# A change to a kernel

A Trainium2 kernel in raw Bass. Each change is traced through the code before it is run; then its result is given, and at the end why.

## The inputs

From the reference program:

~~~python
D_MODEL = 1024
BATCH = 1
SEQ = 1024
DEPTH = 1
D_MIX = D_MODEL
D_SGU = D_MIX // 2
SGU_GROUPS = 4
SGU_GROUP_DIM = D_SGU // SGU_GROUPS
CHUNK = 128
N_HEADS = 8
HEAD_DIM = (D_MIX - D_SGU) // N_HEADS
N_KV_HEADS = 2
GQA_GROUP = N_HEADS // N_KV_HEADS
ROT_DIM = HEAD_DIM // 4
ROPE_THETA = 500000.0
IDX_HEADS = 8
IDX_DIM = 64
TOPK_MAX = 256
Q_BLOCK = 128
D_FF = 4 * D_MODEL
EPS = 1e-6
COL_SIZES = (D_SGU, D_SGU,
             N_HEADS * HEAD_DIM,
             N_KV_HEADS * HEAD_DIM,
             N_KV_HEADS * HEAD_DIM,
             IDX_HEADS * IDX_DIM,
             IDX_DIM,
             IDX_HEADS)
D_IN = sum(COL_SIZES)
_first_inputs = first_inputs
_narrow_inputs = first_inputs
RWKV_WIDTH = D_MODEL // 2
RWKV_HEAD = 64
RWKV_HEADS = RWKV_WIDTH // RWKV_HEAD
DECAY_LORA = 64
AAA_LORA = 64
GATE_LORA = 128
LNX_EPS = 64e-5
DECAY_SCALE = math.exp(-0.5)
SSM_WIDTH = D_MODEL // 2
SSM_GROUP = 16
SSM_GROUPS = SSM_WIDTH // SSM_GROUP
SSM_STATE = 64
def setup_inputs(seed=0):
    out = dict(first_inputs(seed))
    for name, value in second_inputs(seed + 1).items():
        if name != "x":
            out[name + "_2"] = value
    return out
def setup_inputs(seed=0):
    import zlib
    import numpy as np
    out = dict(_drawn_inputs(seed))
    spreads = {}
    factors = {}
    for name, (base, spread) in spreads.items():
        noise = np.random.default_rng([zlib.crc32(name.encode()), seed]).standard_normal(out[name].shape)
        drawn = base * np.exp(spread * noise) if base else spread * noise
        out[name] = __import__('jax').numpy.asarray(drawn.astype(out[name].dtype))
    for name, factor in factors.items():
        out[name] = (out[name] * factor).astype(out[name].dtype)
    return out
~~~

## The kernel

This version passes the check below. Parts that the changes do not touch are left out, as marked.

~~~python
from contextlib import ExitStack, nullcontext
import numpy as np
import concourse.bass as bass
from concourse import mybir
P = 128
S = 1024
D = 1024
HALF = 512
KT = D // P
NT = S // P
D_SGU = 512
HEADS = 8
# ... lines 13 to 15 left out
FT = D_FF // P
# ... lines 17 to 19 left out
SHIFT_TILES = 14
# ... lines 21 to 61 left out
        self.sem = nc.alloc_semaphore(name) if ctx is None else ctx.enter_context(nc.semaphore(name))
        self.n = 0
    def at(self, count):
        return self.n + count
class Share:
    def __init__(self, of, base, every=1):
        self.sem, self.of, self.base, self.every = of.sem, of, base, every
    def at(self, count):
        return self.of.n + self.base + self.every * count
class Core:
# ... lines 72 to 75 left out
        self.psum = ctx.enter_context(nc.psum_tensor("psum", [P, 8, HALF], F32))
# ... lines 77 to 79 left out
        self.mod = self.sbuf(ctx, "mod", [P, 48])
# ... lines 81 to 89 left out
        self.acc_free = self.flag("acc_free")
# ... lines 91 to 125 left out
    def stay_busy(self, pe, bank, times):
        for _ in range(times):
            pe.matmul(self.psum[:, bank, 0:P], self.const("ident"), self.const("ident"), start=True, stop=True)
# ... lines 129 to 133 left out
        at = COL_AT[name][0] + t
        return self.cols[:, at:at + n]
    def const(self, name):
        at, n = CONST_AT[name]
        return self.consts[:, at:at + n]
class Chain:
    def __init__(self, eng, of):
        self.eng, self.of, self.n = eng, of, of.n
    def step(self, ins):
        ins.then_inc(self.of.sem, 1)
        self.n += 1
        return self.n
    def wait(self, n=None):
        self.eng.wait_ge(self.of.sem, self.n if n is None else n)
# ... lines 148 to 151 left out
    sem, value = chain
# ... lines 153 to 169 left out
def rms_norm(nc, K, ctx, src, tiles, out, gain, bias=None, add=None, size=None, eps="eps",
             side=None, store=None):
    size = size or tiles * P
    with ExitStack() as ctx:
        sq = K.sbuf(ctx, "squares", [P, 2, S])
        odd = K.sbuf(ctx, "odd_squares", [P, S])
        root = K.sbuf(ctx, "root", [P, S])
# ... lines 177 to 277 left out
def opening(nc, K, x, of, cos, sin, room, w_val):
    LATER = 2 * KT
    FIRST_BY_PE, ALTERNATE = KT + 1, 3
    psum = K.psum
    with ExitStack() as ctx:
# ... lines 283 to 286 left out
        root, angle, turns, second = (room[:, n, :] for n in (4, 5, 6, 7))
# ... lines 288 to 297 left out
        _, after = K.turn_of_ring()
        by_pe = [s for s in range(FIRST_BY_PE, LATER) if (s - FIRST_BY_PE) % 2 == 0 or s > FIRST_BY_PE + 2 * (ALTERNATE - 1)]
        by_dve = [s for s in range(LATER) if s not in by_pe]
        at = {}
# ... lines 302 to 308 left out
        with nc.Block(no_gpsimd_drain=True) as block:
# ... lines 310 to 368 left out
            def _(dve):
                c = Chain(dve, K.dve_done)
                def add_slab(i):
# ... lines 372 to 377 left out
                    else:
                        dve.wait_ge(slab_added.sem, i)
                        ins = dve.scalar_tensor_tensor(out=to, in0=w, scalar=silu_c[:, k:k + 1], in1=to,
# ... lines 381 to 421 left out
                    act.wait_ge(K.dve_done.sem, at["mod"])
# ... lines 423 to 473 left out
def rotate_and_score(nc, K, x, parts, rot, cos, sin, packed, partner, score, val, w_idx, w_val, bits):
# ... lines 475 to 477 left out
    psum = K.psum
    used0, loaded0 = K.slab_used.n + RING, [f.n for f in K.slab_loaded]
    ahead, after = K.turn_of_ring()
# ... lines 481 to 485 left out
    with ExitStack() as ctx:
# ... lines 487 to 502 left out
        def wait_used(eng, t):
            eng.wait_ge(K.slab_used.sem, used0 + t + 1)
# ... lines 505 to 514 left out
        with nc.Block(no_gpsimd_drain=True) as block:
# ... lines 516 to 656 left out
            def _(dve):
# ... lines 658 to 677 left out
                def add_mod(q):
# ... lines 679 to 689 left out
                    else:
                        dve.wait_ge(mod_added.sem, mod_added.n + q)
                        ins = dve.scalar_tensor_tensor(out=to, in0=slab, scalar=weight, in1=to, op0=ALU.mult,
                                                       op1=ALU.add)
                    ins.then_inc(mod_added.sem, 1)
                def add_head(i):
# ... lines 696 to 703 left out
                    else:
                        dve.wait_ge(score_added, i)
                        ins = dve.scalar_tensor_tensor(out=to, in0=relu(i), scalar=w, in1=to, op0=ALU.mult, op1=ALU.add)
# ... lines 707 to 742 left out
def select_and_gate(nc, K, parts, merged, score, bits, rot, found, cos, sin, packed):
    high, low = parts
    zu = merged[:, 0:4, :]
    TILES = len(SCORED)
# ... lines 747 to 752 left out
    ahead, after = K.turn_of_ring()
    assert ahead
    with ExitStack() as ctx:
# ... lines 756 to 765 left out
        count = K.sbuf(ctx, "count", [P, TILES])
# ... lines 767 to 769 left out
        step = ints("step_bits", [P, 31, TILES])
# ... lines 771 to 791 left out
        with nc.Block(no_gpsimd_drain=True) as block:
# ... lines 793 to 953 left out
            def _(pool):
# ... lines 955 to 988 left out
                def rotate_last(part):
                    rows, other = packed[turned_rows, :], partner[turned_rows, :]
                    if part == 0:
                        pool.wait_ge(rows_packed, 6 * 16 * len(LAST_ROTATED))
                        ins = pool.tensor_tensor(out=rows, in0=rows, in1=cos[turned_rows, :], op=ALU.mult)
                    elif part == 1:
                        ins = pool.tensor_tensor(out=other, in0=other, in1=sin[turned_rows, :], op=ALU.mult)
                    else:
                        pool.wait_ge(rotated, 2)
                        ins = pool.tensor_tensor(out=rows, in0=rows, in1=other, op=ALU.subtract)
# ... lines 999 to 1032 left out
            def _(dve):
# ... lines 1034 to 1075 left out
                def add_mod_bias():
# ... lines 1077 to 1081 left out
                    for first, gain in ((16, "g_post_mix"), (40, "g_post_ffn")):
                        ins = dve.tensor_tensor(out=K.mod[:, first:first + 8], in0=K.mod[:, first:first + 8],
# ... lines 1084 to 1108 left out
                for i in range(31):
# ... lines 1110 to 1116 left out
                    taken = c.step(dve.scalar_tensor_tensor(out=take[:, ours], in0=count[:, ours], scalar=TOPK - 0.5,
# ... lines 1118 to 1121 left out
                    added = add_bit(ours, bit, taken)
# ... lines 1123 to 1151 left out
def attend(nc, K, rot, val, never, found, out, gated):
# ... lines 1153 to 1165 left out
    def due(at, first, every):
        a, rest = divmod(at - first, every)
# ... lines 1168 to 1174 left out
        count, need = K.sbuf(ctx, "count", [P, 1]), K.sbuf(ctx, "ties_needed", [P, 1])
# ... lines 1176 to 1189 left out
        psum = K.psum
# ... lines 1191 to 1468 left out
def mix_and_ffn(nc, K, x_twin, room_twin, hid_twin, weights, x_from, w_up, w_down, gain, bias, first, x_dram, kept, out=None, shared_block=None):
    OUTS, MIX, PAIRS, STEPS = 4, 2 * KT, FT // 2, 56
    SLOTS, REC = 6, 7 * HALF
    x_kept, p1_kept_dram, hid_dram, s2_dram = kept
    ahead, after = K.turn_of_ring()
    assert ahead
    halves = (slice(0, HALF), slice(HALF, S))
    (x, x_operand), (room, room_operand), (hid_b, hid_operand) = x_twin, room_twin, hid_twin
    psum = K.psum
    ones = K.const("ones")
    used0, loaded0 = K.slab_used.n + RING, [f.n for f in K.slab_loaded]
    def plain(at):
        return at.bitcast(F32)
    def tiles(buf, i, n=1):
        return buf[:, i * HALF:(i + n) * HALF]
    if first:
        SQUARES = [("POOL", KT), ("DVE", KT), ("DVE", OUTS), ("DVE", OUTS), ("DVE", OUTS), ("POOL", KT), ("DVE", OUTS - 1),
                   ("PE", 1), ("PE", KT)]
        X2_0, X2_1, Y_0A, Y_1A, Y_1B, X3_1, Y_0E, Y_0L, X3_0 = range(9)
# ... lines 1488 to 1490 left out
    begin, takers, counts = [], [], {"PE": 0, "DVE": 0}
# ... lines 1492 to 1500 left out
    X3_0_SUMS = counts["PE"] - KT
# ... lines 1502 to 1514 left out
    w_landed, tiles_by, w_adds_by = [], [], []
# ... lines 1516 to 1519 left out
    made = [0]
    with ExitStack() as ctx:
# ... lines 1522 to 1525 left out
        pair_high, pair_low = pairs_operand[:, 0:KT * HALF], pairs_operand[:, KT * HALF:2 * KT * HALF]
        source = [(pair_high, pair_low), (late_operand[:, 0:KT * HALF], late_operand[:, KT * HALF:2 * KT * HALF])]
        flat_x, flat_r = (at[:].rearrange("p t s -> p (t s)") for at in (x, room))
        flat_x_operand, flat_r_operand = (at[:].rearrange("p t s -> p (t s)") for at in (x_operand, room_operand))
# ... lines 1530 to 1536 left out
        acc_down, tmp_down = flat_r[:, 6 * HALF:7 * HALF], flat_r[:, 7 * HALF:8 * HALF]
        root_o_down, root_x_down, acc_early = parts[:, 0:2 * HALF], parts[:, 2 * HALF:4 * HALF], parts[:, 4 * HALF:5 * HALF]
# ... lines 1539 to 1558 left out
        (w_rounded, w_split, pair_rounded, pair_split) = K.slab_high, K.slab_split, K.tile_high, K.tile_split
# ... lines 1560 to 1567 left out
        later_x_stored = K.shared_flag("ffn_later_x_stored")
# ... lines 1569 to 1572 left out
        SLABS, OPERANDS = MIX + PAIRS + 1, MIX + KT
# ... lines 1574 to 1579 left out
        tile_ended = Share(product, len(order))
# ... lines 1581 to 1590 left out
        added0 = added.n + (0 if first else MIX)
        def wait(eng, of, count):
            eng.wait_ge(of.sem, of.at(count))
# ... lines 1594 to 1606 left out
        def wait_used(eng, n):
            if n < MIX:
                eng.wait_ge(K.slab_used.sem, used0 + n + 1)
            elif n == MIX:
                wait_product(eng, "p1", 0)
            else:
                wait_product(eng, "p2", n - MIX - 1)
        def wait_taken(eng, j):
            who, count = takers[j]
            wait(eng, {"PE": sq_summed, "DVE": acc_added}[who], count)
        def sq_at(j):
            if first and j < begin[Y_0A]:
                return tiles(flat_r, 8 + j % 2)
            if first and begin[X3_1] <= j < begin[Y_0E]:
                return tiles(pairs, 8 + j - begin[X3_1])
            return sq_down[j % 4]
        def taken_first(j):
# ... lines 1624 to 1627 left out
            deep = 2 if first and j < begin[Y_0A] else 4
# ... lines 1629 to 1639 left out
        def residual(h, t):
            return x[:, t, halves[h]]
        NORMED, AHEAD = OPERANDS + 5 + STEPS, SLABS + 2 * PAIRS + STEPS
        def next_high(h, t):
            return x_operand[:, t, halves[h]]
        def next_low(h, t):
# ... lines 1646 to 1653 stand in the diff
                def load(n):
                    slot = n % RING
                    wait(sp, w_split, n - RING + 1)
# ... lines 1657 to 1664 left out
                def keep_x(h):
                    if first:
                        wait(sp, added, KT * (h + 1))
                    else:
                        wait(sp, added, KT * (h + 1))
                    sp.dma_start(x_kept[:, :, halves[h]], x[:, :, halves[h]]).then_inc(x_stored.sem, 16)
# ... lines 1671 to 1781 left out
                for n in range(STEPS):
                    if 4 <= n + 3 < STEPS:
                        load_w(n + 3)
                    if n + 4 < STEPS:
# ... lines 1786 to 1791 left out
                    if n == 54 and not first:
                        for t in range(OUTS):
# ... lines 1794 to 1806 stand in the diff
                        wait(sp, scaled, t + 1)
                        sp.dma_start(out[:, t, halves[1]], tiles(written[1], t)).then_inc(K.store_done.sem, 16)
                    for t in range(KT):
                        wait(sp, scaled, KT + t + 1)
                        sp.dma_start(out[:, t, halves[0]], tiles(written[0], t)).then_inc(K.store_done.sem, 16)
                    wait(sp, K.store_done, 32 * KT)
            @block.tensor
            def _(pe):
                def sum_of(bank, of, begins=True, ends=True):
                    return pe.matmul(psum[:, bank, :], ones, of, start=begins, stop=ends)
                def mix(half, t, inside=None):
                    i = half * KT + t
                    wait(pe, w_split, i + 1)
                    if i >= 3:
                        wait(pe, mix_squared if first else added, i - 2)
                    for k in range(KT):
                        if t == 0:
                            wait(pe, pair_split, half * KT + k + 1)
# ... lines 1825 to 1832 left out
                def mix_first_two():
# ... lines 1834 to 1836 left out
                    def terms_of_high(i, ks, w, opens=False):
                        for k in ks:
                            if i == 0 and opens:
                                wait(pe, pair_rounded, k + 1)
                            term(i, k, w, high, start=opens and k == 0)
                    def terms_of_low(i, ks):
                        for k in ks:
                            if i == 0:
                                wait(pe, pair_split, k + 1)
# ... lines 1846 to 1865 left out
                def sum_joined(bank, of, count):
                    wait(pe, squares_joined, count)
                    sum_of(bank, of).then_inc(sq_summed.sem, 1)
# ... lines 1869 to 1871 left out
                def sum_squares(bank, group, begins=True, idle=0):
                    many = SQUARES[group][1]
                    for i in range(many):
                        j = begin[group] + i
                        K.stay_busy(pe, 4, idle)
                        wait(pe, sq_made, j + 1)
                        sum_of(bank, sq_at(j), begins=begins and i == 0, ends=i == many - 1).then_inc(sq_summed.sem, 1)
# ... lines 1879 to 1884 left out
                def early(what, m):
                    w_at, k0, slab = (HALF, 0, m) if what == "p1" else (0, KT // 2, m + 1)
                    w = w_high(slab), w_low(slab)
                    for k in range(OUTS):
                        if what == "p1" and m == 0:
                            pe.wait_ge(pair_split.sem, split0 + k + 1)
                        if what == "p2" and m == 0:
                            pe.wait_ge(pair_split.sem, split0 + OUTS + k + 1)
# ... lines 1893 to 1903 left out
                def down(what, n, u):
                    whi, wlo, hhi, hlo = sets[n % 2]
                    last = steps[n + 1][0] != what if n + 1 < STEPS else True
                    if what == "p65":
                        for slot, base, opens in ((1, 0, False), (0, OUTS, u == 0)):
                            for t in range(OUTS):
                                if slot == 0 and u == 0:
                                    wait(pe, c_added, t + 1)
                                pass_over(psum[:, base + t, :], (whi, wlo), slot * HALF + t * P, (hhi, hlo), slot, opens,
                                          u == PAIRS - 1, slot == 1).then_inc(tile_ended.sem, 1)
                        return
# ... lines 1915 to 1920 stand in the diff
                            wait(pe, y_kept, 2 * OUTS + t + 1)
                        if what == "p3" and u == 0:
# ... lines 1923 to 1926 left out
                        mm.then_inc(tile_ended.sem, 1)
                K.stay_busy(pe, 0, 2)
                mix_first_two()
                for i in range(2, MIX):
                    if i == KT:
                        mix(1, 0, lambda: sum_given(0))
                    elif first and i == 13:
                        mix(1, i - KT, lambda: sum_joined(0, tiles(o, 0), KT - 1))
# ... lines 1935 to 1972 left out
                for n, (what, u) in enumerate(steps):
# ... lines 1974 to 1983 left out
                    if n == 51:
                        wait(pe, c_added, 3 * OUTS)
# ... lines 1986 to 1997 stand in the diff
                def square(j, of):
                    if taken_first(j) is not None:
                        wait_taken(act, taken_first(j))
                    act.activation(sq_at(j), of, ACT.Square).then_inc(sq_made.sem, 1)
                logs = []
                def load_log_table(n):
                    act.activation(K.silu_c[:, n:n + 1], K.col("eps"), ACT.Ln)
                def log_of(to, bank):
                    logs.append(to)
                    act.activation(to, psum[:, bank, :], ACT.Ln, scale=1.0 / D, bias=K.col("eps")).then_inc(log_made.sem, 1)
                def root_of(to):
                    wait(act, log_made, len(logs))
                    act.activation(to, to, ACT.Exp, scale=-0.5).then_inc(root_made.sem, 1)
                def root(which):
                    log_of(*which)
                    root_of(which[0])
                def round_normed(h, t, count):
                    wait(act, h_made, 2 * KT + count + 1)
                    act.activation(next_high(h, t), hid_b[:, 2 * t + h, :], ACT.Copy).then_inc(pair_rounded.sem, 1)
                def round_source(half, k):
                    act.activation(tiles(source[half][0], k), room[:, k, halves[half]], ACT.Copy).then_inc(pair_rounded.sem, 1)
# ... lines 2019 to 2023 left out
                def square_output(i):
# ... lines 2025 to 2031 left out
                    else:
                        wait(act, added, i + 1)
                        of = residual(half, t)
                    act.activation(tiles(stage, i % 2), of, ACT.Square).then_inc(mix_squared.sem, 1)
                def square_first_x(t):
                    act.wait_ge(added.sem, added0 + t + 1)
                    act.activation(tiles(o, t), residual(0, t), ACT.Square).then_inc(sq_made.sem, 1)
# ... lines 2039 to 2242 left out
                for n in range(STEPS):
# ... lines 2244 to 2256 left out
                    if 43 <= n < 47:
# ... lines 2258 to 2262 left out
                        square(begin[Y_1A] + t, tiles(y22, t) if first else residual(1, OUTS + t))
                    if n == 49:
                        for t in range(OUTS):
                            wait(act, c_added, 2 * OUTS + t + 1)
                            square(begin[Y_1B] + t, tiles(y12, t) if first else residual(1, t))
                    if n == 50:
                        load_log_table(3)
                    if n == 51:
                        wait(act, summed, 4 if first else 3)
                        root(((root_o_down if first else root_x_down)[:, halves[1]], 4))
                    if first and n >= 52:
                        for t in {52: (0,), 53: (1, 2), 54: (3, 4), 55: (5, 6, 7)}[n]:
                            square_x(X3_1, 1, t, 2 * KT + t + 1)
                if first:
                    for t in range(OUTS):
                        wait(act, tile_ended, tiles_by[STEPS - 2] + t + 1)
# ... lines 2279 to 2297 stand in the diff
                        round_normed(0, t, KT + t)
                else:
                    for t in range(OUTS):
                        wait(act, c_added, 3 * OUTS + t + 1)
                        square(begin[Y_0E] + t, residual(0, OUTS + t))
                        if t == 1:
                            load_log_table(2)
                    wait(act, sq_summed, counts["PE"])
                    root((root_x_down[:, halves[0]], 6))
            @block.gpsimd
            def _(pool):
# ... lines 2309 to 2326 left out
                def join_squares(group, of, before):
                    for t in range(1, KT):
                        wait(pool, sq_made, begin[group] + t + 1)
# ... lines 2330 to 2335 stand in the diff
                    if m < PAIRS:
                        store_p1(m)
# ... lines 2338 to 2340 left out
                    store_record(i)
                for k in range(PAIRS):
# ... lines 2343 to 2348 stand in the diff
                    return dve.tensor_tensor(out=low, in0=of, in1=plain(high), op=ALU.subtract)
                def split_w(n):
# ... lines 2351 to 2355 left out
                def rest_of_w(n):
                    wait(dve, w_rounded, n + 1)
                    rest(w_high(n), w_low(n), K.ring[:, n % RING, :]).then_inc(w_split.sem, 1)
                def wait_root(count):
                    wait(dve, root_made, count)
# ... lines 2361 to 2364 left out
                def step(ins):
                    made[0] += 1
                    ins.then_inc(tmp_made.sem, 1)
                def add_scaled(h, t, of, column, count, tmp, root_o, op=ALU.add):
# ... lines 2369 to 2371 left out
                    wait(dve, tmp_made, made[0])
                    to = residual(h, t)
                    dve.tensor_tensor(out=to, in0=to, in1=tmp, op=op).then_inc(added.sem, 1)
                    last_read[:] = [added, added0 - added.n + count + 1]
                def add_square(group, i, to, opens):
                    j = begin[group] + i
                    wait(dve, sq_made, j + 1)
                    if opens:
                        dve.tensor_copy(to, sq_at(j)).then_inc(acc_added.sem, 1)
                    else:
                        wait(dve, acc_added, takers[j][1] - 1)
                        dve.tensor_tensor(out=to, in0=to, in1=sq_at(j), op=ALU.add).then_inc(acc_added.sem, 1)
                def rest_of_source(half, k):
                    high, low = source[half]
                    wait(dve, pair_rounded, half * KT + k + 1)
                    rest(tiles(high, k), tiles(low, k), room[:, k, halves[half]]).then_inc(pair_split.sem, 1)
# ... lines 2388 to 2417 left out
                def rest_of_first_h(k):
# ... lines 2419 to 2421 left out
                    if bias is None:
                        ins = dve.tensor_tensor(out=low, in0=of, in1=high, op=ALU.subtract)
                    else:
                        ins = dve.scalar_tensor_tensor(out=low, in0=of, scalar=bias(k), in1=high, op0=ALU.add, op1=ALU.subtract)
# ... lines 2426 to 2430 left out
                def make_term(of, a, b, sign=None):
                    if sign is None:
                        ins = dve.tensor_tensor(out=wide(of[2]), in0=a, in1=b, op=ALU.subtract)
                    else:
                        ins = dve.scalar_tensor_tensor(out=wide(of[2]), in0=a, scalar=-1.0, in1=b, op0=ALU.mult, op1=ALU.subtract)
# ... lines 2436 to 2512 left out
                def output_of(h, t):
                    if h == 0 and t >= OUTS:
                        return psum[:, t - OUTS, :]
                    return tiles((y11, (y12, y22)[t // OUTS])[h], t % OUTS)
                def add_second(h, t, count):
                    add_scaled(h, t, output_of(h, t), 40, count, tmp_down, root_o_down, ALU.add if t < OUTS else ALU.subtract)
# ... lines 2519 to 2629 left out
                for n in range(STEPS):
# ... lines 2631 to 2670 left out
                    if n == 49:
                        for t in range(OUTS):
                            add_square(Y_1B, t, acc_down, False)
# ... lines 2674 to 2677 left out
                    if first and n >= 51:
                        for t in {51: (0,), 52: (1, 2), 53: (3, 4), 54: (5, 6), 55: (7,)}[n]:
                            add_second(1, t, 2 * KT + t)
# ... lines 2681 to 2685 left out
                    if n + 2 < STEPS:
                        add_down_weights(n + 2)
                if first:
                    def normed(half, t):
# ... lines 2690 to 2721 stand in the diff
                        add_output(residual(0, OUTS + t), residual(0, OUTS + t), t, ALU.subtract)
                        if 1 <= t <= 2:
                            add_square(Y_0E, t - 1, acc_early, False)
                    wait(dve, dw_split, STEPS)
# ... lines 2726 to 2728 left out
    for f, many in ((w_rounded, AHEAD + (2 if first else 0)), (w_split, AHEAD + (2 if first else 0)),
                    (pair_rounded, NORMED + (2 * KT if first else 0)), (pair_split, NORMED + (2 * KT if first else 0)),
                    (product, len(order) + tiles_by[-1]), (kept_by_act, 3 * PAIRS + 3 * OUTS), (relus_done, 4 * PAIRS),
                    (hidden_made, 4 * PAIRS), (h_made, (4 if first else 2) * KT), (h_shifted, 2 * KT if first else 0), (t_made, 4), (x_stored, 32),
                    (w_added_up, 3 * PAIRS + w_adds_by[-1]), (seeded, PAIRS), (c_made, 2 * PAIRS + (3 if first else 4) * OUTS), (t_hid, 3 * PAIRS),
                    (early_added, 0 if first else 3 * OUTS),
# ... lines 2735 to 2741 stand in the diff
        f.n += many
    for n in range(SLABS):
        K.slab_loaded[n % RING].n += 16 if n < MIX else 32
# ... lines 2745 to 2748 left out
    for b, f in enumerate(weights_in):
        f.n += (16 * PAIRS if b < 2 else 0) + w_landed[max(range(b, STEPS, 3))]
    for b, f in enumerate(hidden_in):
        f.n += 16 * (PAIRS // 2) + 16 * len(range(b, STEPS, 4))
    if not first:
        K.store_done.n += 32 * KT
    return ahead_of_next
# ... lines 2756 to 2764 left out
def shift_and_features(nc, K, h, parts, parts_dram, decay_dram, gate_dram, mag, s5_dram, w_ahead, block):
# ... lines 2766 to 2768 left out
    N = SHIFT_TILES + GATE_TILES
    psum = K.psum
    used0, loaded0 = K.slab_used.n + RING, [f.n for f in K.slab_loaded]
    high0, split0, tile0 = K.slab_high.n - 2, K.slab_split.n - 2, K.tile_split.n - 2 * KT
    free0, mixed0, load0 = K.acc_free.n + 2, K.posted.n + 2, K.load_done.n
    pe_sem, act_sem, dve_sem = K.pe_done.sem, K.act_done.sem, K.dve_done.sem
# ... lines 2775 to 2780 stand in the diff
    for j in range(WT):
        PE_EVENTS += [("rates", j, 0)] + ([("bonus", j - 1)] if j else []) + [("rates", j, 1), ("sums", j)]
# ... lines 2783 to 2796 left out
    with ExitStack() as ctx:
# ... lines 2798 to 2808 left out
        M, B = SSM_TILES, BLOCK
        dt, are, small, em, theta, turns, cos, sin, half, t0, t1, nr, ar, ai, rden, cr, ci = (
            buf(n, (P, M)) for n in (
                "dt", "are", "dt_are", "expm1", "theta", "theta_turns", "cos_theta", "sin_theta", "sin_half", "s5_t0",
                "s5_t1", "nr", "abar_re", "abar_im", "rden", "coef_re", "coef_im"))
# ... lines 2814 to 2822 left out
        rest = flat[:, 2 * M * P + 2 * M * PW * 16:]
# ... lines 2824 to 2834 left out
        made = {}
# ... lines 2836 to 2852 left out
        def at(g):
            return slice(g * HALF, (g + 1) * HALF)
        def rkv(j, g):
            base = 1 + 3 * (j % 2)
            return [zm[:, base + i, at(g)] for i in range(3)]
# ... lines 2858 to 2864 stand in the diff
            eng.wait_ge(K.posted.sem, mixed0 + n + 1)
        def steps_of(n):
            j, i = (n - 4) // 3, (n - 4) % 3
            return (j, i) if n >= 4 and j < WT else (None, None)
        with nullcontext():
            @block.vector
            def _(dve):
                c = Chain(dve, K.dve_done)
                def done(event, ins):
                    assert c.step(ins) == dve_at[event]
# ... lines 2875 to 2881 stand in the diff
                    t, to = SHIFT_ORDER[n], zm[:, room_of(n), 1:S]
                    dve.wait_ge(K.acc_free.sem, free0 + n + 1)
# ... lines 2884 to 2899 left out
                    done(("before", j, g), dve.tensor_tensor(out=tmp[:, g, :], in0=run[:, g, :], in1=rate[:, g, :],
                                                             op=ALU.subtract))
# ... lines 2902 to 3117 left out
            def _(sp):
# ... lines 3119 to 3177 left out
                for n in range(N):
# ... lines 3179 to 3190 left out
                    if n >= SHIFT_TILES:
                        t = n - SHIFT_TILES
                        sp.wait_ge(K.acc_free.sem, free0 + n + 1)
# ... lines 3194 to 3199 left out
                    if n == 25:
                        sp.wait_ge(dve_sem, made["q"])
# ... lines 3202 to 3206 left out
                    if n == N - 1:
                        sp.wait_ge(dve_sem, made["table"])
# ... lines 3209 to 3215 left out
                sp.wait_ge(decay_stored.sem, decay_stored.n + 32 * WT)
            @block.tensor
            def _(pe):
# ... lines 3219 to 3228 stand in the diff
                        cols = slice(k * P, (k + 1) * P)
                        for m, (w, x) in enumerate(((w_high, high), (w_high, low), (w_low, high))):
# ... lines 3231 to 3234 left out
                def part_of_half(n, g, k):
                    cols = slice(k * P, (k + 1) * P)
                    whi, wlo = w_ahead[n]
# ... lines 3238 to 3240 left out
                    if g == 0 and k == KT - 1:
                        mm.then_inc(K.slab_used.sem, 1)
                def first_two():
# ... lines 3244 to 3249 stand in the diff
                            if k:
                                part_of_half(1, g, k - 1)
                def gate_lora(j, g):
# ... lines 3253 to 3255 left out
                    c.step(pe.matmul(psum[:, bank, :], up[:, 1, j * P:(j + 1) * P], zm[:, 4, at(g)], start=True, stop=True))
                def rates(j, g):
# ... lines 3258 to 3261 left out
                    c.step(pe.matmul(psum[:, 5, :], up[64:128, 0, cols], zm[64:128, 0, at(g)], start=True, stop=True))
# ... lines 3263 to 3276 left out
                def turn_win(o):
                    pe.wait_ge(dve_sem, made["win", o])
# ... lines 3279 to 3284 left out
                def lags(g):
                    pe.wait_ge(dve_sem, made["q"])
# ... lines 3287 to 3294 left out
                for n in range(N):
# ... lines 3296 to 3300 left out
                    if n in (25, 26):
                        lags(n - 25)
# ... lines 3303 to 3308 stand in the diff
                                gate_lora(j, g)
                    j, i = (n - 3) // 3, (n - 3) % 3
# ... lines 3311 to 3320 left out
            def _(act):
                c = Chain(act, K.act_done)
                def done(event, ins):
                    assert c.step(ins) == act_at[event]
                def keep(n):
                    wait_used(act, n)
                    if n < SHIFT_TILES:
# ... lines 3328 to 3333 left out
                        act.activation(zm[:, room_of(n), :], banks(n), ACT.Identity, scale=one_less[:, t:t + 1]) \
                            .then_inc(K.acc_free.sem, 1)
                    else:
# ... lines 3337 to 3343 left out
                        act.activation(stage(t), banks(n), ACT.Sigmoid).then_inc(K.acc_free.sem, 1)
# ... lines 3345 to 3360 left out
                    act.wait_ge(dve_sem, dve_at["before", j, g])
# ... lines 3362 to 3439 left out
def rwkv_chunks(nc, K, parts_dram, con, decay, y, bonus, gate, room, more_room, u_tokens, u_dram, block, w_parts):
    H, LEVELS = HEADS, 4
    TURNS = 4
    with ExitStack() as ctx:
# ... lines 3444 to 3485 left out
        idle = buf("idle", (P, 3))
        log_of_eps = buf("log_of_eps", (P, 1))
        psum = K.psum
# ... lines 3489 to 3513 left out
        with nullcontext():
# ... lines 3515 to 3788 left out
            def _(act):
# ... lines 3790 to 3839 left out
                def load_log_table():
                    act.activation(log_of_eps[:], K.col("lnx_eps"), ACT.Ln)
# ... lines 3842 to 3888 left out
            def _(dve):
# ... lines 3890 to 3953 left out
                def make_rho(n):
                    dve.wait_ge(maps_ready, n + 1)
                    for c in range(2):
                        ins = dve.tensor_tensor(out=rho[:, c], in0=bank_heads(4 + c, P)[:, :, 0:CH],
                                                in1=parts[:, n % 2, RHO, :, chunk(c)], op=ALU.add)
                    ins.then_inc(rho_made, 1)
                def make_y(n):
                    dve.wait_ge(inside_copied, 2 * n + 2)
                    dve.wait_ge(y_ready, n + 1)
                    for c in range(2):
                        at = y[:, :, n * P + c * CH:n * P + (c + 1) * CH]
                        ins = dve.tensor_tensor(out=at, in0=bank_heads(5)[:, c * WT:(c + 1) * WT, :], in1=at, op=ALU.add)
                    ins.then_inc(y_made, 1)
                def scale_y(n):
                    dve.wait_ge(rooted, n + 1)
                    dve.wait_ge(squared, n + 1)
                    for j in range(WT):
                        at = y[:, j, tokens(n)]
                        ins = dve.scalar_tensor_tensor(out=at, in0=at, scalar=K.col("lnx_w", j),
# ... lines 3973 to 4037 left out
            def _(pool):
# ... lines 4039 to 4054 left out
                def decays(n):
                    if n:
                        pool.wait_ge(m_made, n)
                    for c in range(2):
                        ins = pool.tensor_tensor(
# ... lines 4060 to 4083 left out
PW = BLOCK + 1
# ... lines 4085 to 4088 left out
    ahead, after = K.turn_of_ring()
# ... lines 4090 to 4166 left out
def rwkv_output(nc, K, out, y, parts, w_parts, g_a, gate_dram, s5, s5_dram, u_dram, last_tile, block):
# ... lines 4168 to 4171 left out
    psum = K.psum
    used0, loaded0 = K.slab_used.n + RING, [f.n for f in K.slab_loaded]
    high0, split0, tile0, xhigh0 = K.slab_high.n, K.slab_split.n, K.tile_split.n, K.tile_high.n
    free0, gated0, load0, pool0 = K.acc_free.n + 2, K.posted.n + 2, K.load_done.n, K.pool_done.n
    ahead, after = K.turn_of_ring()
# ... lines 4177 to 4179 left out
    squared, normed, var_copied = (last_tile[n] for n in ("squared", "normed", "var_copied"))
# ... lines 4181 to 4200 left out
        def wait_used(eng, n):
            eng.wait_ge(K.slab_used.sem, used0 + n + 1)
# ... lines 4203 to 4312 left out
def ssm_blocks(nc, K, s5, u, y, block):
    mag, table, q, win_t, toeplitz = s5
    N, B, QUADS = SSM_TILES, BLOCK, SSM_TILES // 4
    psum = K.psum
    with ExitStack() as ctx:
# ... lines 4318 to 4322 left out
        idle = K.sbuf(ctx, "idle", [P, 1])
# ... lines 4324 to 4326 left out
        at, last_four = {}, {"outputs_ready": out_ready, "y_made": y_made}
# ... lines 4328 to 4475 left out
def combine(nc, K, ya, yb, ys, gate, gate_dram, last_four, block):
# ... lines 4477 to 4483 left out
    psum = K.psum
    weights = [K.dram["w_glu"][n // 2 + KT * (n % 2)] for n in range(N)]
    ahead, after = K.turn_of_ring()
# ... lines 4487 to 4489 left out
    def halves(x):
# ... lines 4491 to 4622 left out
def build(nc, dram):
    with ExitStack() as ctx:
        K = Core(nc, ctx, dram)
        full, narrow = KT * P, WT * P
        K.ring_order = [
            (dram["w_ada"], full), ([dram["w_rot"][t] for t in ROT_ORDER], full), (dram["w_v"], full),
            (dram["w_out"], full), ([dram["w_shift"][t] for t in SHIFT_ORDER], full), (dram["w_u2"], full),
            (dram["w_rwkv_proj"], narrow), ([dram["w_glu"][n // 2 + KT * (n % 2)] for n in range(2 * KT)], narrow),
            (dram["w_out2"], full),
        ]
        K.passing = []
# ... lines 4634 to 4659 left out
        with ExitStack() as mid:
            x2 = K.twin(mid, "x2", [P, KT, S])
            o, o_operand = K.twin(mid, "o", [P, FT // 2, HALF])
            w_ahead = mix_and_ffn(nc, K, x2, (merged, merged_operand), (o, o_operand), dram["w_out"], x_t, dram["w_ff1"], dram["w_ff2"], lambda t: K.mod[:, 32 + t:33 + t],
# ... lines 4664 to 4678 left out
        with ExitStack() as sm:
            y = K.sbuf(sm, "y", [P, WT, S])
            with ExitStack() as rw:
                M = SSM_TILES
# ... lines 4683 to 4724 left out
        at, n = CONST_AT[name]
# ... lines 4726 to 4779 left out
        at = R_AT[name][0] + i * m.shape[1]
# ... lines 4781 to 4811 left out
def kernel(**inputs):
# ... lines 4813 to 4816 left out
    dram = {k[3:]: nc.dram_tensor(k, a.shape, mybir.dt.from_np(a.dtype), kind="ExternalInput").ap()
            for k, a in arrays.items()}
    name, shape = _OUT
    dram["out"] = nc.dram_tensor(name, shape, F32, kind="ExternalOutput").ap()
# ... lines 4821 to 4823 left out
~~~

## The check

Each version is built for the chip and then run in the instruction-level simulator with its race detector on. The run must end, and the outputs must be finite and agree with the reference within bounds. A version can fail by a data race, a semaphore race, a deadlock, NaN or inf, wrong values, a read of memory that it has not written, or a refusal by the build. The simulator fills memory that was never written with NaN and refuses most reads of bytes that still belong to an earlier tile. The race detector takes semaphore waits and drains, with what follows from them, as order. Queue order serves between TensorE's matmuls and transposes, except in the row-tile case below; on another engine it does not order a compute instruction's write after an earlier compute instruction's read, whatever the distance. It also counts as data races, when nothing orders them, two engines on one PSUM bank and 32-partition quadrant, reads included; two matmuls from different row tiles of one tiling mode into one bank and quadrant; and two Pool instructions in which different Q7 cores both read or both write the same 16 partitions, the cores being counted from each operand's start partition. A wait on an engine's compute instruction covers its earlier compute instructions. Most reads of SBUF or PSUM bytes last written under another tensor's name are refused, padding included.

## Change 1, to the kernel above

~~~diff
--- before.py
+++ after.py
@@ -1646,8 +1646,15 @@
             return hid_operand[:, 2 * t + h, :]
         def next_w(n):
             at = slice(n * KT * P, (n + 1) * KT * P)
-            return pair_high[:, 0:4 * HALF][:, at], pair_high[:, 4 * HALF:8 * HALF][:, at]
-        ahead_of_next = [next_w(n) for n in range(2)] if first else None
+            return flat_r_operand[:, 8 * HALF:12 * HALF][:, at], flat_r_operand[:, 12 * HALF:16 * HALF][:, at]
+        FIRST_NORMED = 4
+        second_tmp = (tmp_down, acc_down)
+        def close_last_sum(pe):
+            for t in range(KT):
+                K.stay_busy(pe, 6, 2)
+                wait(pe, sq_made, begin[X3_0] + t + 1)
+                pe.matmul(psum[:, 4, :], ones, sq_at(begin[X3_0] + t), start=t == 0, stop=t == KT - 1).then_inc(sq_summed.sem, 1)
+        ahead_of_next = ([next_w(n) for n in range(2)], FIRST_NORMED, close_last_sum) if first else None
         with nc.Block(no_gpsimd_drain=True) if shared_block is None else nullcontext(shared_block) as block:
             @block.sync
             def _(sp):
@@ -1794,13 +1801,14 @@
                             wait(sp, scaled, t + 1)
                             sp.dma_start(out[:, t, halves[1]], tiles(written[1], t)).then_inc(K.store_done.sem, 16)
                 if first:
-                    sp.wait_ge(added.sem, added0 + 3 * KT)
-                    sp.dma_start(x_dram[:, :, halves[1]], x[:, :, halves[1]]).then_inc(later_x_stored.sem, 16)
+                    for t in range(KT):
+                        sp.wait_ge(added.sem, added0 + 2 * KT + t + 1)
+                        sp.dma_start(x_dram[:, t, halves[1]], x[:, t, halves[1]]).then_inc(later_x_stored.sem, 16)
                     for t in range(KT):
                         sp.wait_ge(added.sem, added0 + 3 * KT + t + 1)
                         sp.dma_start(x_dram[:, t, halves[0]], x[:, t, halves[0]]).then_inc(stored.sem, 16)
                     wait(sp, stored, 16 * KT)
-                    wait(sp, later_x_stored, 16)
+                    wait(sp, later_x_stored, 16 * KT)
                     wait(sp, sq_summed, counts["PE"])
                 else:
                     for t in range(OUTS, KT):
@@ -1915,6 +1923,8 @@
                     base, opens = {"p1": (0, u == 0), "p2": (OUTS, u == 0), "p7": (0, False), "p4": (0, False),
                                    "p3": (OUTS, False)}[what]
                     for t in range(OUTS):
+                        if first and n == STEPS - 1 and t == OUTS - 1:
+                            sum_joined(5, sq_at(begin[X3_1]), 2 * (KT - 1))
                         if what == "p7" and u == 0:
                             wait(pe, y_kept, OUTS + t + 1)
                         if what == "p4" and u == 0:
@@ -1986,12 +1996,8 @@
                         sum_acc(4, acc_down, (KT if first else 0) + 3 * OUTS)
                     down(what, n, u)
                 wait(pe, acc_added, counts["DVE"])
-                if first:
-                    sum_joined(5, sq_at(begin[X3_1]), 2 * (KT - 1))
                 sum_of(6, acc_early, ends=False)
                 sum_squares(6, Y_0L, begins=False)
-                if first:
-                    sum_squares(7, X3_0, idle=2)
             @block.scalar
             def _(act):
                 relus = [0]
@@ -2279,19 +2285,25 @@
                         square(begin[Y_0E] + t, psum[:, t, :])
                         if t == 2:
                             load_log_table(0)
+                    wait(act, sq_summed, X3_0_SUMS - 1)
+                    log_of(root_x_down[:, halves[1]], 5)
                     wait(act, sq_summed, X3_0_SUMS)
-                    root((root_o_down[:, halves[0]], 6))
+                    log_of(root_o_down[:, halves[0]], 6)
+                    root_of(root_x_down[:, halves[1]])
+                    root_of(root_o_down[:, halves[0]])
+                    wait(act, later_x_stored, 16 * KT)
+                    for t in range(FIRST_NORMED):
+                        round_normed(1, t, t)
                     for t in range(KT):
                         square_x(X3_0, 0, t, 3 * KT + t + 1)
-                        if t == 1:
-                            root((root_x_down[:, halves[1]], 5))
-                    wait(act, later_x_stored, 16)
-                    for t in range(KT):
+                        if t == 5:
+                            load_log_table(0)
+                    for t in range(FIRST_NORMED, KT):
                         round_normed(1, t, t)
-                        if t == 3:
+                        if t == 5:
                             wait(act, sq_summed, X3_0_SUMS + KT)
-                            log_of(root_x_down[:, halves[0]], 7)
-                        if t == 5:
+                            log_of(root_x_down[:, halves[0]], 4)
+                        if t == 6:
                             root_of(root_x_down[:, halves[0]])
                     wait(act, stored, 16 * KT)
                     for t in range(KT):
@@ -2330,6 +2342,16 @@
                         if t > 1:
                             wait(pool, squares_joined, before + t - 1)
                         pool.tensor_tensor(out=of[0], in0=of[0], in1=of[t], op=ALU.add).then_inc(squares_joined.sem, 1)
+                def rest_of_normed(half, t, count):
+                    pool.wait_ge(pair_rounded.sem, pair_rounded.at(NORMED + count + 1))
+                    pool.tensor_tensor(out=next_low(half, t), in0=hid_b[:, 2 * t + half, :], in1=plain(next_high(half, t)),
+                                       op=ALU.subtract).then_inc(pair_split.sem, 1)
+                def add_odd_second(t):
+                    wait(pool, tmp_made, 3 * KT + t + 1)
+                    pool.wait_ge(added.sem, added0 + 3 * KT + t)
+                    to = residual(0, t)
+                    pool.tensor_tensor(out=to, in0=to, in1=second_tmp[1], op=ALU.add if t < OUTS else ALU.subtract) \
+                        .then_inc(added.sem, 1)
                 if first:
                     join_squares(X2_0, [tiles(o, t) for t in range(KT)], 0)
                 for m in range(PAIRS + 2):
@@ -2343,6 +2365,14 @@
                     store_s2(16 + k)
                 if first:
                     join_squares(X3_1, [sq_at(begin[X3_1] + t) for t in range(KT)], KT - 1)
+                    for t in range(FIRST_NORMED):
+                        rest_of_normed(1, t, t)
+                    for t in range(1, KT, 2):
+                        add_odd_second(t)
+                    for t in range(FIRST_NORMED, KT):
+                        rest_of_normed(1, t, t)
+                    for t in range(KT):
+                        rest_of_normed(0, t, KT + t)
             @block.vector
             def _(dve):
                 def rest(high, low, of):
@@ -2690,32 +2720,44 @@
                         dve.scalar_tensor_tensor(out=hid_b[:, 2 * t + half, :], in0=residual(half, t), scalar=out(t),
                                                  in1=root_x_down[:, halves[half]], op0=ALU.mult, op1=ALU.mult) \
                             .then_inc(h_made.sem, 1)
-                    def rest_of_normed(half, t, count):
-                        dve.wait_ge(pair_rounded.sem, pair_rounded.at(NORMED + count + 1))
-                        rest(next_high(half, t), next_low(half, t), hid_b[:, 2 * t + half, :]).then_inc(pair_split.sem, 1)
+                    def scale_second(t):
+                        if t >= 2:
+                            dve.wait_ge(added.sem, added0 + 3 * KT + t - 1)
+                        step(dve.scalar_tensor_tensor(out=second_tmp[t % 2], in0=output_of(0, t), scalar=K.mod[:, 40 + t:41 + t],
+                                                      in1=root_o_down[:, halves[0]], op0=ALU.mult, op1=ALU.mult))
+                        assert made[0] == 3 * KT + t + 1
+                    def add_even_second(t):
+                        wait(dve, tmp_made, 3 * KT + t + 1)
+                        dve.wait_ge(added.sem, added0 + 3 * KT + t)
+                        to = residual(0, t)
+                        dve.tensor_tensor(out=to, in0=to, in1=second_tmp[0], op=ALU.add if t < OUTS else ALU.subtract) \
+                            .then_inc(added.sem, 1)
                     def split_next_w(n):
                         high, low = next_w(n)
                         dve.wait_ge(K.slab_loaded[n].sem, loaded_next[n] + 16)
                         dve.tensor_copy(high, K.ring[:, n, :]).then_inc(w_rounded.sem, 1)
                         wait(dve, w_rounded, AHEAD + n + 1)
                         rest(high, low, K.ring[:, n, :]).then_inc(w_split.sem, 1)
+                    wait(dve, tile_ended, tiles_by[STEPS - 2])
+                    split_next_w(0)
                     for t in range(OUTS - 1):
                         add_square(Y_0E, t, acc_early, False)
-                    wait(dve, tile_ended, tiles_by[STEPS - 1])
-                    split_next_w(0)
                     split_next_w(1)
-                    wait_root(6)
-                    for t in range(KT):
-                        add_second(0, t, 3 * KT + t)
                     wait(dve, dw_split, STEPS)
                     wait(dve, dh_split, STEPS)
-                    for half, root_at in ((1, 7), (0, 8)):
-                        wait_root(root_at)
-                        for t in range(KT + 1):
-                            if t < KT:
-                                normed(half, t)
-                            if t:
-                                rest_of_normed(half, t - 1, (1 - half) * KT + t - 1)
+                    wait_root(6)
+                    for t in range(FIRST_NORMED):
+                        normed(1, t)
+                    wait_root(7)
+                    for t in range(0, KT, 2):
+                        scale_second(t)
+                        add_even_second(t)
+                        scale_second(t + 1)
+                    for t in range(FIRST_NORMED, KT):
+                        normed(1, t)
+                    wait_root(8)
+                    for t in range(KT):
+                        normed(0, t)
                 else:
                     for t in range(OUTS):
                         wait(dve, tile_ended, tiles_by[STEPS - 2] + t + 1)
@@ -2735,7 +2777,7 @@
                     (sq_made, len(takers)), (acc_added, counts["DVE"]), (sq_summed, counts["PE"]), (tmp_made, made[0]),
                     (summed, 4 if first else 3), (root_made, 8 if first else 4), (log_made, 8 if first else 4),
                     (added, 4 * KT if first else MIX), (stored, 16 * KT if first else 0),
-                    (later_x_stored, 16 if first else 0),
+                    (later_x_stored, 16 * KT if first else 0),
                     (squares_joined, 2 * (KT - 1) if first else 0),
                     (scaled, 0 if first else 2 * KT), (mix_squared, MIX), (mix_added, MIX), (residual_late, 16),
                     (K.load_done, 16 * (1 + KT)), (K.slab_used, MIX)):
@@ -2775,6 +2817,7 @@
     pe0, act0, dve0 = K.pe_done.n, K.act_done.n, K.dve_done.n
     ahead, after = K.turn_of_ring()
     assert ahead
+    w_ahead, begun, close_last_sum = w_ahead
     PE_EVENTS = [("gate", j, g) for j in range(WT) for g in range(2)]
     ACT_EVENTS = ["gate_in", "decay_in"] + [("gate", j, g) for j in range(WT) for g in range(2)]
     DVE_EVENTS = ["one_less"]
@@ -2858,7 +2901,8 @@
         def stage(t):
             return zm[:, t % 2, :]
         def banks(n):
-            return psum[:, 2 * (n % 2):2 * (n % 2) + 2, :]
+            at = 4 + 2 * n if n < 2 else 2 * (n % 2)
+            return psum[:, at:at + 2, :]
         def wait_used(eng, n):
             eng.wait_ge(K.slab_used.sem, used0 + n + 1)
         def wait_mixed(eng, n):
@@ -2875,7 +2919,8 @@
                     c.wait()
                 def split_w(n):
                     dve.wait_ge(K.slab_loaded[n % RING].sem, loaded0[n % RING] + 16 * (n // RING + 1))
-                    wait_used(dve, n - 2)
+                    if n >= 4:
+                        wait_used(dve, n - 2)
                     split(dve, (K.slab_high.sem, high0 + n + 1), K.ring[:, n % RING, :], w_high[:, n % 2, :],
                           w_low[:, n % 2, :]).then_inc(K.slab_split.sem, 1)
                 def mix(n):
@@ -3219,10 +3264,10 @@
                 c = Chain(pe, K.pe_done)
                 def product(n, inside=None):
                     pe.wait_ge(K.slab_split.sem, split0 + n + 1)
-                    if n < SHIFT_TILES + 2:
+                    if n >= SHIFT_TILES + 2:
+                        pe.wait_ge(K.acc_free.sem, free0 + n - 1)
+                    elif n >= 4:
                         wait_mixed(pe, n - 2)
-                    else:
-                        pe.wait_ge(K.acc_free.sem, free0 + n - 1)
                     for k in range(KT):
                         if k == KT // 2 and inside:
                             inside()
@@ -3244,6 +3289,8 @@
                     pe.wait_ge(K.slab_split.sem, split0 + 2)
                     for g in (1, 0):
                         for k in range(KT + 1):
+                            if g == 1 and k == begun:
+                                close_last_sum(pe)
                             if k < KT:
                                 pe.wait_ge(K.tile_split.sem, tile0 + (1 - g) * KT + k + 1)
                                 part_of_half(0, g, k)
@@ -3303,6 +3350,7 @@
                     if n == 2:
                         pe.wait_ge(K.load_done.sem, load0 + 32)
                         pe.wait_ge(act_sem, act_at["decay_in"])
+                        wait_mixed(pe, 1)
                     if n in (2, 3):
                         for j in (2 * n - 4, 2 * n - 3):
                             for g in range(2):
~~~

### Trace

1. Hunks in order.
- `next_w` moves from `pair_high` to `flat_r_operand` tiles 8 to 15. `FIRST_NORMED = 4`, `second_tmp` and the closure `close_last_sum` (PE, banks 4 and 6, `sq_made`, `sq_summed`) are new, and the return value becomes a triple.
- SP stores the second half of x per tile; `later_x_stored` goes from 16 to 16*KT.
- PE `down`: `sum_joined(5, ...)` moves into the last step, before t = 3.
- PE tail: `sum_joined(5)` and `sum_squares(7, X3_0)` go.
- ACT: logs of banks 5 and 6 are paired, four `round_normed` come earlier, and the last log reads bank 4.
- Pool: `rest_of_normed` and `add_odd_second` are added.
- DVE: `scale_second` and `add_even_second` are added, with a new order.
- Count: `later_x_stored` 16*KT.
- `shift_and_features`: unpacks the triple; `banks(0)` is 4 and 5, `banks(1)` is 6 and 7; the waits for n < 4 are thinned; `close_last_sum(pe)` is called in `first_two`; `wait_mixed(pe, 1)` is added at n == 2.

2. Bounds of `next_w`. `room` is indexed over KT tiles of S, so its flat row is 8*1024 = 16*HALF. High takes tiles 8 to 11 and low 12 to 15. Each n spans KT*P = 1024 = 2*HALF, so n = 0 and 1 fill exactly four tiles of each. The writer is `split_next_w`, after `wait(dve, tile_ended, tiles_by[STEPS - 2])`. As `tiles_by[-1]` is the total, this covers PE through step 54. Whether step 55's operands avoid these tiles depends on `sets`, which is left out.

3. Sum of bank 5. Could `sum_joined` before t = 3 of step 55 block itself? It needs `squares_joined` at 2*7 = 14. Pool's second `join_squares` waits only on X3_1 squares and its own additions, and ACT issues those squares at steps 52 to 55, ahead of its wait for `tile_ended`. The DVE additions feeding them, {51: (0,), ..., 55: (7,)}, also precede DVE's final tile wait. No printed wait in that chain asks for tile 3. Bank 5 now makes increment X3_0_SUMS - 1, and `Y_0L` on bank 6 makes X3_0_SUMS. ACT waits for these in that order.

4. Split additions. DVE: scale 0 and add 0 (`added` reaches 3*KT + 1 = 25), then scale 1, then scale 2 waiting for 25. Pool's add 1 waits for `tmp_made` 26 and `added` 25, and makes 26. DVE's add 2 waits for 26 and makes 27. Scale 3 rewrites `second_tmp[1]` after waiting for 26, which is Pool's read of it. At the end, scale 7 waits for 30, DVE's add 6 makes 31 and Pool's add 7 makes 32 = 4*KT. Pool's operands here are x and SBUF temporaries, so the Trainium skill's PSUM page, under which GpSimd cannot touch PSUM, is respected. This closes.

5. Banks in `first_two`. At g = 1 the products go to banks 5 and 7, while `close_last_sum` writes banks 4 and 6. Could `stay_busy(pe, 6, 2)` collide with ACT's read of bank 6? At k = 4, PE has already passed `tile0 + 4`. That follows Pool's `pair_split`, which follows ACT's `round_normed`, itself after the logs of 5 and 6. The collision is closed by `wait_ge(K.tile_split.sem, tile0 + ...)`. Groups 4 and 6 of the products open only at g = 0. Before its write of bank 4, g = 0 waits for `tile0 + KT + 1`; Pool supplies that after ACT rounds half 0, which comes after ACT's log of bank 4.

6. The waits inside `close_last_sum`. Its line is `wait(pe, sq_made, begin[X3_0] + t + 1)`, and `wait` is `eng.wait_ge(of.sem, of.at(count))`, where `at` returns `self.n + count`. What is `n` when the line runs?
The closure is called from `shift_and_features`, which receives it as `w_ahead`, the return value of `mix_and_ffn`. Before `return ahead_of_next`, the loop with `(sq_made, len(takers))` executes `f.n += many`. So `n` already includes this whole call.

7. Numbers, with n0 the value of `sq_made.n` on entry. `SQUARES` holds 8+8+4+4+4+8+3+1+8 = 48 squares, and `begin[X3_0]` is 40. The intended first wait is n0 + 41. The emitted one is n0 + 48 + 41 = n0 + 89, and the last is n0 + 96. Every square of this call together makes only n0 + 48.
Could `sq_made` be a view with a fixed base? `Share` has no `n` to add to, and its `at` also reads `of.n` live. The printed `f.n += many` needs an object with `n`, as in the class whose `at` is printed. Neither saves the wait. Other new lines carry captured bases, such as `added0 + 3 * KT + t` and `free0 + n - 1`; this one does not.

8. Could later squares satisfy it? PE stands at k = 4 of `first_two`, and no matmul after it on PE issues. ACT's squares of X3_0 use `sq_down[j % 4]`; j = 44 reuses j = 40's slot and, with `deep` 4, needs PE's take of j = 40, the sum PE has not issued. ACT therefore stops near t = 4. Even if those squares went on, ACT's `wait(act, sq_summed, X3_0_SUMS + KT)` needs all eight sums. SP likewise waits for `sq_summed` at `counts["PE"]`. A second `mix_and_ffn` is behind all of these on the same queues, so it cannot supply 41 more increments.
Deferring block bodies would not help, since the callee's body cannot be registered before its argument exists, which is after the addition.

9. Remaining places. Dropping the `wait_used` for n < 4 leaves slabs 2 and 3 to fill `w_high` slots 0 and 1, which slabs 0 and 1 no longer use (they come from `w_ahead`). `banks(2)` and `banks(3)` are 0,1 and 2,3, and the printed new lines give them no wait on the mixes of 0 and 1. Their last readers were DVE's `output_of(0, t >= 4)`, and `first_two`'s wait on tile splits of half 0 follows those reads through `normed(0, t)`. `later_x_stored` is 16*KT at its producer, both waiters and the count.

10. Weighing. The storage reuse in step 2 rests partly on left-out lines and is only possible as a fault. The wait in step 7 is unreachable on every schedule: PE asks for 48 more squares than exist, ACT and SP wait for PE's sums, and nothing else raises `sq_made`. The forecast is a deadlock in the first FFN's closing sum.

Verdict before the run: it deadlocks (chance of passing: 5 in 100).

### Result

The version deadlocked.

~~~text
DeadlockException: Deadlock detected!
simulate(): machine quiescent with 61 timeline(s) still parked — deadlock:
  core 0 I-10506: parked on SemWait { wait: SyncWait { sync_type: semaphore, id: 153, ant_name: Some("ffn_square_summed"), wait_mode: sem_ge_imm, wait_value: Some(4), wait_reg: None }, receive_overhead_ns: 8 }
  core 0 I-10769: parked on SemWait { wait: SyncWait { sync_type: semaphore, id: 108, ant_name: Some("tile_high"), wait_mode: sem_ge_imm, wait_value: Some(98), wait_reg: None }, receive_overhead_ns: 35 }
  core 0 I-12020: parked on SemWait { wait: SyncWait { sync_type: semaphore, id: 156, ant_name: Some("ffn_root_made"), wait_mode: sem_ge_imm, wait_value: Some(8), wait_reg: None }, receive_overhead_ns: 7 }
[cut]
~~~

## Trying a fix

Step 7 found it: `close_last_sum` reads `sq_made.n` after its update. The cut message omits PE's line; `ffn_square_summed` 4 matches ACT's j = 44 slot wait, `tile_high` 98 likely Pool's, and `ffn_root_made` 8 DVE's. A repair needs the base captured inside `mix_and_ffn`.

~~~diff
--- before.py
+++ after.py
@@ -1650,8 +1650,9 @@
         FIRST_NORMED = 4
         second_tmp = (tmp_down, acc_down)
+        squares0 = sq_made.n
         def close_last_sum(pe):
             for t in range(KT):
                 K.stay_busy(pe, 6, 2)
-                wait(pe, sq_made, begin[X3_0] + t + 1)
+                pe.wait_ge(sq_made.sem, squares0 + begin[X3_0] + t + 1)
                 pe.matmul(psum[:, 4, :], ones, sq_at(begin[X3_0] + t), start=t == 0, stop=t == KT - 1).then_inc(sq_summed.sem, 1)
         ahead_of_next = ([next_w(n) for n in range(2)], FIRST_NORMED, close_last_sum) if first else None
~~~

The wait now asks for 41 to 48 squares above the entry value, which ACT makes as PE takes the earlier ones. PE's sums then release ACT's slot waits, the log of bank 4 and root 8. No count or space changes. The new risk is a hidden fault: `sq_at` slots are now read after the callee's buffers may have been released, and the storage of `next_w` rests on left-out lines. Passing is still the likelier outcome. Chance of passing: 77 in 100.

The patched version passed the check.

The run confirms that the captured base removes the deadlock and that no fault shows behind it in the simulator; the patched version was not run on a chip. The patch cures the fault, adds no order beyond the intended waits and gives up no part of the change. The slot match at j = 44 rests on how `takers` is filled, which is left out. No run tested the change's other hunks alone, and the printed code shows no other place to mend.

## Why change 1 failed

The rule that decides the case comes from the code: `at` reads `n` when it is called, so a wait means the intended square only while `n` is still the entry value. Before the change, `sum_squares(7, X3_0, idle=2)` ran inside `mix_and_ffn`, ahead of `f.n += many`, and that protected the same wait. A chip would hang too: the Trainium skill's page on debugging hangs names unsatisfiable semaphore waits as a cause.

The trace in hindsight. Step 6 decided it by asking what `n` is when the line runs; step 7 gave the numbers. Step 8's "ACT therefore stops near t = 4" fits the message. Step 10 is false where "PE asks for 48 more squares than exist": the wait it stops at, n0+89, asks 41 more than the 48 that the call can make; only the last, n0+96, asks 48 more. Steps 7 and 8 took the build-up of `begin` and `takers` from left-out lines, and the message fits it. Step 2 left open whether step 55's operands meet the new `next_w` tiles, through `sets`. The patched version keeps that placement, and its pass shows no fault there in the simulator. Step 9 is too broad where it says the printed new lines give `banks(2)` and `banks(3)` no wait on the mixes of 0 and 1: the added `wait_mixed(pe, 1)` stands in PE's n == 2 pass, ahead of its n == 3 pass, so it serves at least `banks(3)` if `product(3)` is called in that pass, a call that is left out.

To carry over. When a wait moves into a closure that another function calls later, check whether its base counter is read at call time and has been advanced by then; capture the base where the closure is defined.
